# A change to a kernel

A Trainium2 kernel in Tile. Each change is traced through the code before it is run; then its result is given, and at the end why.

## The reference

~~~python
import math
import jax, jax.numpy as jnp
from jax import lax
import numpy as np
D_MODEL = 1024
BATCH = 1
SEQ = 1024
DEPTH = 2
N_MIXERS = 2
GRID_W = 64
Q_BLOCK = 128
EPS = 1e-6
A_HEAD_DIM = 64
A_N_HEADS = D_MODEL // (2 * A_HEAD_DIM)
A_ROT = A_HEAD_DIM // 4
ROPE_THETA_1D = 500000.0
B_HEAD_DIM = 128
B_N_HEADS = D_MODEL // B_HEAD_DIM
B_N_KV = max(1, B_N_HEADS // 4)
B_GROUP = B_N_HEADS // B_N_KV
ROPE_THETA_AXIAL = 10000.0
D_FF = -(-8 * D_MODEL // (3 * 256)) * 256
N_A_LAYERS = (DEPTH + 1) // 2
N_B_LAYERS = DEPTH // 2
kernel_name = "hybrid_diffattn_axialgqa_adaln_encoder"
def rmsnorm(x, g):
    xf = x.astype(jnp.float32)
    y = xf * lax.rsqrt(jnp.mean(xf * xf, axis=-1, keepdims=True) + EPS)
    return (y * g.astype(jnp.float32)).astype(x.dtype)
def rope_angles(pos, dim, theta):
    half = dim // 2
    freqs = theta ** (-jnp.arange(half, dtype=jnp.float32) / half)
    ang = pos.astype(jnp.float32)[:, None] * freqs[None, :]
    return jnp.cos(ang), jnp.sin(ang)
def apply_rope(x, cos, sin):
    shape = (1, x.shape[1]) + (1,) * (x.ndim - 3) + (cos.shape[-1],)
    c = cos.reshape(shape).astype(x.dtype)
    s = sin.reshape(shape).astype(x.dtype)
    x1, x2 = jnp.split(x, 2, axis=-1)
    return jnp.concatenate([x1 * c - x2 * s, x2 * c + x1 * s], axis=-1)
def lambda_init_fn(layer_idx):
    return 0.8 - 0.6 * math.exp(-0.3 * layer_idx)
def diff_attention(h, w_qkv, w_o, lq1, lk1, lq2, lk2, subln_g, lam_init, cos, sin):
    B_, S, _ = h.shape
    qkv = h @ w_qkv
    q, k, v = jnp.split(qkv, 3, axis=-1)
    q = q.reshape(B_, S, A_N_HEADS, 2, A_HEAD_DIM)
    k = k.reshape(B_, S, A_N_HEADS, 2, A_HEAD_DIM)
    v = v.reshape(B_, S, A_N_HEADS, 2 * A_HEAD_DIM)
    q = jnp.concatenate([apply_rope(q[..., :A_ROT], cos, sin), q[..., A_ROT:]], axis=-1)
    k = jnp.concatenate([apply_rope(k[..., :A_ROT], cos, sin), k[..., A_ROT:]], axis=-1)
    q = q * (A_HEAD_DIM ** -0.5)
    lam = (jnp.exp(jnp.sum(lq1.astype(jnp.float32) * lk1.astype(jnp.float32)))
           - jnp.exp(jnp.sum(lq2.astype(jnp.float32) * lk2.astype(jnp.float32)))
           + lam_init)
    nb = S // Q_BLOCK
    qb = q.reshape(B_, nb, Q_BLOCK, A_N_HEADS, 2, A_HEAD_DIM).transpose(1, 0, 2, 3, 4, 5)
    def block(qi):
        s = jnp.einsum('bqhcd,bkhcd->bhcqk', qi, k).astype(jnp.float32)
        p = jax.nn.softmax(s, axis=-1)
        w = (p[:, :, 0] - lam * p[:, :, 1]).astype(v.dtype)
        return jnp.einsum('bhqk,bkhe->bqhe', w, v)
    o = lax.map(block, qb)
    o = o.transpose(1, 0, 2, 3, 4).reshape(B_, S, A_N_HEADS, 2 * A_HEAD_DIM)
    o = rmsnorm(o, subln_g) * (1.0 - lam_init)
    return o.reshape(B_, S, A_N_HEADS * 2 * A_HEAD_DIM) @ w_o
def axial_gqa(h, w_qkv, w_o, qnorm_g, knorm_g, cos_r, sin_r, cos_c, sin_c):
    B_, S, _ = h.shape
    qkv = h @ w_qkv
    nq = B_N_HEADS * B_HEAD_DIM
    nkv = B_N_KV * B_HEAD_DIM
    q = qkv[..., :nq].reshape(B_, S, B_N_HEADS, B_HEAD_DIM)
    k = qkv[..., nq:nq + nkv].reshape(B_, S, B_N_KV, B_HEAD_DIM)
    v = qkv[..., nq + nkv:].reshape(B_, S, B_N_KV, B_HEAD_DIM)
    q = rmsnorm(q, qnorm_g)
    k = rmsnorm(k, knorm_g)
    half = B_HEAD_DIM // 2
    q = jnp.concatenate([apply_rope(q[..., :half], cos_r, sin_r), apply_rope(q[..., half:], cos_c, sin_c)], axis=-1)
    k = jnp.concatenate([apply_rope(k[..., :half], cos_r, sin_r), apply_rope(k[..., half:], cos_c, sin_c)], axis=-1)
    q = (q * (B_HEAD_DIM ** -0.5)).reshape(B_, S, B_N_KV, B_GROUP, B_HEAD_DIM)
    nb = S // Q_BLOCK
    qb = q.reshape(B_, nb, Q_BLOCK, B_N_KV, B_GROUP, B_HEAD_DIM).transpose(1, 0, 2, 3, 4, 5)
    def block(qi):
        s = jnp.einsum('bqhgd,bkhd->bhgqk', qi, k).astype(jnp.float32)
        p = jax.nn.softmax(s, axis=-1).astype(v.dtype)
        return jnp.einsum('bhgqk,bkhd->bqhgd', p, v)
    o = lax.map(block, qb)
    o = o.transpose(1, 0, 2, 3, 4, 5).reshape(B_, S, nq)
    return o @ w_o
def swiglu(h, w_in, w_out):
    gate, up = jnp.split(h @ w_in, 2, axis=-1)
    return (jax.nn.silu(gate) * up) @ w_out
def setup_inputs(seed: int = 0) -> dict:
    key = jax.random.key(seed)
    ks = jax.random.split(key, 24)
    f32 = jnp.float32
    D = D_MODEL
    nrm = lambda k, shape, s: jax.random.normal(k, shape, f32) * s
    b_qkv_out = B_N_HEADS * B_HEAD_DIM + 2 * B_N_KV * B_HEAD_DIM
    return {
        "x": nrm(ks[0], (BATCH, SEQ, D), 1.0),
        "c": nrm(ks[1], (BATCH, D), 1.0),
        "ada_w": nrm(ks[2], (DEPTH, D, 6 * D), 0.5 * D ** -0.5),
        "ada_b": nrm(ks[3], (DEPTH, 6 * D), 0.01),
        "norm1_g": 1.0 + nrm(ks[4], (DEPTH, D), 0.02),
        "norm2_g": 1.0 + nrm(ks[5], (DEPTH, D), 0.02),
        "a_w_qkv": nrm(ks[6], (N_A_LAYERS, D, 3 * D), D ** -0.5),
        "a_w_o": nrm(ks[7], (N_A_LAYERS, D, D), D ** -0.5),
        "a_lam_q1": nrm(ks[8], (N_A_LAYERS, A_HEAD_DIM), 0.1),
        "a_lam_k1": nrm(ks[9], (N_A_LAYERS, A_HEAD_DIM), 0.1),
        "a_lam_q2": nrm(ks[10], (N_A_LAYERS, A_HEAD_DIM), 0.1),
        "a_lam_k2": nrm(ks[11], (N_A_LAYERS, A_HEAD_DIM), 0.1),
        "a_subln_g": 1.0 + nrm(ks[12], (N_A_LAYERS, 2 * A_HEAD_DIM), 0.02),
        "b_w_qkv": nrm(ks[13], (N_B_LAYERS, D, b_qkv_out), D ** -0.5),
        "b_w_o": nrm(ks[14], (N_B_LAYERS, B_N_HEADS * B_HEAD_DIM, D), (B_N_HEADS * B_HEAD_DIM) ** -0.5),
        "b_qnorm_g": 1.0 + nrm(ks[15], (N_B_LAYERS, B_HEAD_DIM), 0.02),
        "b_knorm_g": 1.0 + nrm(ks[16], (N_B_LAYERS, B_HEAD_DIM), 0.02),
        "f_w_in": nrm(ks[17], (DEPTH, D, 2 * D_FF), D ** -0.5),
        "f_w_out": nrm(ks[18], (DEPTH, D_FF, D), D_FF ** -0.5),
        "final_g": 1.0 + nrm(ks[19], (D,), 0.02),
    }
def reference(x, c, ada_w, ada_b, norm1_g, norm2_g, a_w_qkv, a_w_o, a_lam_q1, a_lam_k1,
              a_lam_q2, a_lam_k2, a_subln_g, b_w_qkv, b_w_o, b_qnorm_g, b_knorm_g,
              f_w_in, f_w_out, final_g):
    S = x.shape[1]
    rows = S // GRID_W
    t = jnp.arange(S, dtype=jnp.int32)
    row_pos = jnp.broadcast_to(jnp.arange(rows, dtype=jnp.int32)[:, None], (rows, GRID_W)).reshape(S)
    col_pos = jnp.broadcast_to(jnp.arange(GRID_W, dtype=jnp.int32)[None, :], (rows, GRID_W)).reshape(S)
    cos_a, sin_a = rope_angles(t, A_ROT, ROPE_THETA_1D)
    cos_r, sin_r = rope_angles(row_pos, B_HEAD_DIM // 2, ROPE_THETA_AXIAL)
    cos_c, sin_c = rope_angles(col_pos, B_HEAD_DIM // 2, ROPE_THETA_AXIAL)
    cond = jax.nn.silu(c)
    for i in range(DEPTH):
        mod = (cond @ ada_w[i] + ada_b[i])[:, None, :]
        shift1, scale1, gate1, shift2, scale2, gate2 = jnp.split(mod, 6, axis=-1)
        h = rmsnorm(x, norm1_g[i]) * (1.0 + scale1) + shift1
        j = i // N_MIXERS
        if i % N_MIXERS == 0:
            y = diff_attention(h, a_w_qkv[j], a_w_o[j], a_lam_q1[j], a_lam_k1[j],
                               a_lam_q2[j], a_lam_k2[j], a_subln_g[j],
                               lambda_init_fn(i), cos_a, sin_a)
        else:
            y = axial_gqa(h, b_w_qkv[j], b_w_o[j], b_qnorm_g[j], b_knorm_g[j],
                          cos_r, sin_r, cos_c, sin_c)
        x = x + gate1 * y
        h = rmsnorm(x, norm2_g[i]) * (1.0 + scale2) + shift2
        x = x + gate2 * swiglu(h, f_w_in[i], f_w_out[i])
    return rmsnorm(x, final_g)
_drawn_inputs = setup_inputs
def setup_inputs(seed=0):
    import zlib
    import numpy as np
    out = dict(_drawn_inputs(seed))
    spreads = {}
    factors = {'ada_b': 3.309,
     'norm1_g': 8.0,
     'norm2_g': 6.912,
     'a_lam_q1': 6.535,
     'a_lam_k1': 8.0,
     'a_lam_q2': 64.0,
     'a_subln_g': 8.0,
     'b_qnorm_g': 8.0,
     'b_knorm_g': 8.0,
     'final_g': 8.307,
     'a_lam_k2': 8.0}
    for name, (base, spread) in spreads.items():
        noise = np.random.default_rng([zlib.crc32(name.encode()), seed]).standard_normal(out[name].shape)
        drawn = base * np.exp(spread * noise) if base else spread * noise
        out[name] = __import__('jax').numpy.asarray(drawn.astype(out[name].dtype))
    for name, factor in factors.items():
        out[name] = (out[name] * factor).astype(out[name].dtype)
    return out
~~~

## The kernel

This version passes the check below. Parts that the changes do not touch are left out, as marked.

~~~python
import numpy as np
import concourse.bass as bass
import concourse.tile as tile
from concourse import mybir
from concourse.masks import make_identity
F32 = mybir.dt.float32
F32R = mybir.dt.float32r
AF = mybir.ActivationFunctionType
ALU = mybir.AluOpType
AX = mybir.AxisListType
P = 128
S = 1024
D = 1024
KT = 8
# ... lines 15 to 21 stand in the diff
PSUM = bass.MemoryType.PSUM
C_ADAB = 0
C_N1 = 96
C_N2 = 112
C_FG = 128
C_C = 136
# ... lines 28 to 34 left out
class Trunk:
    def __init__(self, tc, a, out):
        self.tc, self.nc, self.a, self.out = tc, tc.nc, a, out
        self.cnt = 0
        self.wlo = None
# ... lines 40 to 42 left out
    def t(self, pool, tag, shape=None, dt=F32):
        return pool.tile(list(shape or [P, S]), dt, tag=tag, name=self.nm(tag))
    def hslot(self, dt=F32R):
        return self.t(self.hp, "h", [P, CH], dt)
    def hpair(self):
        return (self.hslot(), self.hslot())
    def bank(self, tag):
        return self.t(self.banks[tag], tag, [P, CH])
    def weights(self, src, n=S, dst=None, raw=None):
        nc = self.nc
        if raw is None:
            raw = self.t(self.wp, "wraw")
        nc.sync.dma_start(out=raw[:, :n], in_=src)
        if dst is None:
            dst = self.t(self.wp, "whi", dt=F32R), self.t(self.wp, "wlo", dt=F32R)
        hi, lo = dst
        with self.tc.high_priority(offset=WAHEAD):
            self.split(hi[:, :n], lo[:, :n], raw[:, :n], self.wlo)
        return hi, lo
    def split(self, hi, lo, src, eng=None):
        self.nc.scalar.copy(out=hi, in_=src)
        (eng or self.nc.vector).tensor_tensor(out=lo, in0=src, in1=hi.bitcast(F32), op=ALU.subtract)
    def mm3(self, ps, w, xs, n, w0=0, first=True, last=True):
        whi, wlo = w
        mm = self.nc.tensor.matmul
        for k in range(n):
            ws = slice((w0 + k) * P, (w0 + k + 1) * P)
            xh, xl = xs[k]
            mm(ps, lhsT=whi[:, ws], rhs=xh, start=first and k == 0, stop=False)
            mm(ps, lhsT=whi[:, ws], rhs=xl, start=False, stop=False)
            mm(ps, lhsT=wlo[:, ws], rhs=xh, start=False, stop=last and k == n - 1)
    def ada_steps(self, layer, j, dst, pool, tag, apool):
        nc = self.nc
        box = {}
        def step(kt):
            w = self.t(pool, tag)
            nc.sync.dma_start(out=w, in_=self.a["ada_w"][layer, kt * P:(kt + 1) * P, j * D:(j + 1) * D])
            if kt == 0:
                box["acc"] = self.t(apool, "acc")
            if pool is self.wp:
                dst = box["acc"] if kt == 0 else w
                nc.scalar.activation(out=dst, in_=w, func=AF.Copy, scale=self.cond[:, kt:kt + 1])
                if kt:
                    nc.gpsimd.tensor_tensor(out=box["acc"], in0=box["acc"], in1=w, op=ALU.add)
            else:
                self.ada_acc(box["acc"], w, kt)
        def fin():
            ps = self.bank("M")
# ... lines 91 to 96 stand in the diff
            self.nc.vector.tensor_scalar(out=acc, in0=w, scalar1=sc, scalar2=None, op0=ALU.mult)
        else:
            self.nc.vector.scalar_tensor_tensor(out=acc, in0=w, scalar=sc, in1=acc, op0=ALU.mult, op1=ALU.add)
    def ada_out(self, ps, dst, layer, j, d0, n):
        b = C_ADAB + layer * 48 + j * 8 + d0
        self.nc.vector.tensor_tensor(out=dst[:, d0:d0 + n], in0=ps[:, :n], in1=self.sm[:, b:b + n], op=ALU.add)
    def make_a(self, dst, g_col, scale):
# ... lines 104 to 110 stand in the diff
        else:
            (eng or nc.gpsimd).tensor_tensor(out=box["sq"][:, :n], in0=box["sq"][:, :n], in1=sq[:, :n], op=ALU.add)
    def rowsum(self, ps, sq, n=4):
        for i in range(n):
            self.nc.tensor.matmul(ps[:, i:i + 1], lhsT=sq[:, i * P:(i + 1) * P], rhs=self.ones[:, 0:1], start=True, stop=True)
    def bcast(self, ps, r, n=4):
        nc = self.nc
        hi = self.t(self.sp, "rhi", [P, 4], F32R)
        lo = self.t(self.sp, "rlo", [P, 4], F32R)
        nc.vector.tensor_copy(out=hi[:, :n], in_=r)
        nc.vector.tensor_tensor(out=lo[:, :n], in0=r, in1=hi[:, :n].bitcast(F32), op=ALU.subtract)
        for i in range(n):
            o = ps[:, i * P:(i + 1) * P]
            nc.tensor.matmul(o, lhsT=hi[:, i:i + 1].to_broadcast([P, P]), rhs=self.identr, start=True, stop=False)
            nc.tensor.matmul(o, lhsT=lo[:, i:i + 1].to_broadcast([P, P]), rhs=self.identr, start=False, stop=True)
    def norm_rb(self, sq, n=4):
        nc = self.nc
        ps = self.bank("A")
        self.rowsum(ps, sq, n)
        v = self.t(self.sp, "v8", [P, 4])
        nc.vector.tensor_scalar(out=v[:, :n], in0=ps[:, :n], scalar1=1.0 / D, scalar2=EPS, op0=ALU.mult, op1=ALU.add)
        r = self.t(self.sp, "r8", [P, 4])
        nc.gpsimd.tensor_tensor(out=r[:, :n], in0=v[:, :n], in1=self.nhalf[:, :n], op=ALU.pow)
        self.bcast(ps, r[:, :n], n)
        return ps
# ... lines 136 to 142 stand in the diff
            nc.scalar.activation(out=hi, in_=u, func=AF.Identity, bias=b, scale=1.0)
            nc.vector.scalar_tensor_tensor(out=lo, in0=u, scalar=b, in1=hi.bitcast(F32), op0=ALU.add, op1=ALU.subtract)
        return [lambda d=d: step(d) for d in range(KT)]
    def rope(self, pool, tag, z, cos, sin, mask, out, eng=None):
        nc = self.nc
        sh = self.t(pool, tag)
        nc.vector.stream_shuffle(sh, z, mask)
        eng = eng or nc.vector
        nc.gpsimd.tensor_tensor(out=z, in0=z, in1=cos, op=ALU.mult)
        eng.tensor_tensor(out=sh, in0=sh, in1=sin, op=ALU.mult)
        eng.tensor_tensor(out=out, in0=z, in1=sh, op=ALU.add)
# ... lines 154 to 160 left out
    def pack_q(self, q):
        nc = self.nc
        r = []
        for c in range(2):
            ts_ = [self.hslot(), self.hslot()]
            for m in range(2):
                a, b = (slice(0, 64), slice(64, P)) if m == 0 else (slice(64, P), slice(0, 64))
                src = q[a, c * CH:(c + 1) * CH]
# ... lines 169 to 172 left out
    def pack_k(self, k):
        nc = self.nc
        r = []
        for c in range(2):
            lo = self.hslot()
            ts_ = [self.hslot(), self.hslot()]
            for m in range(2):
                a, b = (slice(0, 64), slice(64, P)) if m == 0 else (slice(64, P), slice(0, 64))
                src = k[a, c * CH:(c + 1) * CH]
# ... lines 182 to 186 left out
    def v_natural(self, vp, vt):
        nc = self.nc
        hi = self.t(vp, "v", dt=F32R)
        lo = self.t(vp, "v", dt=F32R)
        for half in range(2):
# ... lines 192 to 195 left out
            cs = slice(half * CH, half * CH + CH)
# ... lines 197 to 200 left out
    def p_transpose(self, w, pt, qb):
        nc = self.nc
        for half in range(2):
# ... lines 204 to 207 left out
            src = ps.rearrange("p (a b) -> p a b", a=4)
            hi, lo = pt[half]
            self.split(hi[:, :, qb * P:(qb + 1) * P], lo[:, :, qb * P:(qb + 1) * P], src)
    def av(self, v, pt, ps):
        mm = self.nc.tensor.matmul
        vh, vl = v
        for k in range(KT):
            ks = slice(k * P, (k + 1) * P)
            hi, lo = pt[k // 4][0][:, k % 4, :], pt[k // 4][1][:, k % 4, :]
# ... lines 217 to 219 left out
    def attention(self, units, fills, part1, part2, after, depth=2):
        st = [part1(*un) for un in units[:depth]]
        late = None
        for i, un in enumerate(units):
            if i + depth < len(units):
                st.append(part1(*units[i + depth]))
            if late:
                after(*late)
                late = None
            part2(*un, st.pop(0))
            for f in fills[i]:
                f()
            if un == (7, 7):
                self.wo.load(6)
            if un[1] % 2 == 1:
                late = un
        after(*late)
# ... lines 237 to 249 stand in the diff
            self.ident = cp.tile([P, P], F32, name="ident")
            make_identity(nc, self.ident)
            self.identr = cp.tile([P, P], F32R, name="identr")
            nc.vector.tensor_copy(out=self.identr, in_=self.ident)
            self.ones = cp.tile([P, 1], F32, name="ones")
            nc.vector.memset(self.ones, 1.0)
            self.nhalf = cp.tile([P, 8], F32, name="nhalf")
            nc.vector.memset(self.nhalf, -0.5)
            self.cond = cp.tile([P, 8], F32, name="cond")
            nc.scalar.activation(out=self.cond, in_=sm[:, C_C:C_C + 8], func=AF.Silu)
            self.mods = [[cp.tile([P, 8], F32, name=f"mod{i}_{j}") for j in range(6)] for i in range(2)]
# ... lines 261 to 270 stand in the diff
    def start(self):
        nc, a = self.nc, self.a
        m, av = self.mods[0], self.avec[0][0]
        hs = [[None] * KT, [None] * KT]
        S0, S1 = self.t(self.pss, "S"), self.t(self.pss, "S")
        accs = [[S0[:, :CH], S0[:, CH:]], [S1[:, :CH], S1[:, CH:]], [self.bank("T"), None]]
        with self.tc.tile_pool(name="st", bufs=2) as st, self.tc.tile_pool(name="stx", bufs=4) as stx, \
                self.tc.tile_pool(name="stw", bufs=1) as stw, \
                self.tc.tile_pool(name="sta", bufs=4) as sta:
            xs = [[None] * KT, [None] * KT]
            aq = {}
            def load_x(c):
                rows = []
                for i in range(4 * c, 4 * c + 4):
                    x = self.t(stx, "x0")
                    nc.sync.dma_start(out=x, in_=a["x"][i * P:(i + 1) * P, :])
                    sq = self.t(st, "sq")
# ... lines 288 to 302 left out
            def load_ada(q):
                for j in (1, 0):
                    aq[q, j] = w = self.t(sta, "aq", [P, 8, 256])
                    c0 = j * D + q * 256
# ... lines 307 to 351 left out
        self.w0 = ws[2]
        return hs, accs
    def lam(self, tp):
        nc, cp, sm = self.nc, self.cp, self.sm
        raw = self.t(tp, "tmp")
# ... lines 357 to 377 left out
    def layer0_attn(self, hs, tiles, od):
        nc, tc, a = self.nc, self.tc, self.a
        m = self.mods[0]
        self.wlo = nc.gpsimd
        with tc.tile_pool(name="a_tab", bufs=1, reuse_waits="tile") as tab, \
                tc.tile_pool(name="a_v", bufs=2, reuse_waits="tile") as vp, \
                tc.tile_pool(name="a_tmp", bufs=3, reuse_waits="tile") as tp, \
                tc.tile_pool(name="a_e", bufs=5, reuse_waits="tile") as ep, \
                tc.tile_pool(name="a_p", bufs=6, reuse_waits="tile") as pp:
# ... lines 387 to 397 left out
            def qkv_steps(h):
                box = {}
                def mm(i, c):
# ... lines 401 to 406 left out
                    if c == 1:
                        if i < 2:
                            rope_fin(h, i, box["z"])
                        else:
                            vt[h] = box["z"]
                return [lambda i=i, c=c: mm(i, c) for i in range(3) for c in range(2)]
            for i in range(3):
                z = self.t(tp, "tmp") if i < 2 else self.t(tab, "vz")
                for c in range(2):
                    if tiles[i][c] is None:
                        tiles[i][c] = self.bank("M")
                        self.mm3(tiles[i][c], self.w0, hs[c], KT)
                    evac(i, z, c, tiles[i][c])
                if i < 2:
                    rope_fin(0, i, z)
                else:
# ... lines 423 to 435 stand in the diff
            units = [(h, u) for h in range(8) for u in range(8)]
            pts, s4 = {}, {}
            def part1(h, u):
                if u % 4 == 0:
                    s4[h, u // 4] = self.t(self.sp, "s4", [P, 4])
# ... lines 441 to 445 left out
            def after(h, u):
                if u % 4 == 1:
                    pts["a"] = self.bank("A")
# ... lines 449 to 482 left out
        with self.tc.high_priority(offset=SAHEAD):
# ... lines 484 to 488 left out
        nc, sp = self.nc, self.sp
        o = self.t(tp, "tmp")
        nc.scalar.copy(out=o[:, :CH], in_=ps)
# ... lines 492 to 509 left out
    def layer1_attn(self, hs, od, xsrc):
        nc, tc, a = self.nc, self.tc, self.a
        m = self.mods[1]
        with tc.tile_pool(name="b_tab", bufs=1, reuse_waits="tile") as tab, \
                tc.tile_pool(name="b_v", bufs=2, reuse_waits="tile") as vp, \
                tc.tile_pool(name="b_tmp", bufs=4, reuse_waits="tile") as tp, \
                tc.tile_pool(name="b_e", bufs=3, reuse_waits="tile") as ep, \
                tc.tile_pool(name="b_p", bufs=6, reuse_waits="tile") as pp:
# ... lines 518 to 521 left out
            def steps(idx, kind, n, reload=False, bank=None):
# ... lines 523 to 543 left out
                def fin():
                    if kind == "v":
                        vt[n] = box["z"]
                        return
                    ps = self.bank("M")
                    self.rowsum(ps, box["sq"], 8)
                    ss = self.t(self.sp, "qss", [P, 8])
                    nc.vector.tensor_scalar(out=ss, in0=ps[:, :8], scalar1=1.0 / 128, scalar2=EPS, op0=ALU.mult, op1=ALU.add)
                    r = self.t(self.sp, "qr", [P, 8])
                    nc.gpsimd.tensor_tensor(out=r, in0=ss, in1=self.nhalf, op=ALU.pow)
                    q = box["sq"]
                    self.rope(ep, "e", box["z"], cos, sin, SH_B, q)
                    if kind == "k":
                        for c in range(2):
                            rb = self.bank("M")
                            self.bcast(rb, r[:, c * 4:c * 4 + 4])
                            cs = slice(c * CH, c * CH + CH)
                            nc.vector.tensor_tensor(out=q[:, cs], in0=q[:, cs], in1=rb, op=ALU.mult)
                        ks[n] = self.split_halves(q)
                    else:
                        nc.vector.tensor_scalar(out=r, in0=r, scalar1=128.0 ** -0.5, scalar2=None, op0=ALU.mult)
                        qs[n] = (self.split_halves(q), r)
                return [lambda: mm(0), lambda: mm(1)]
            S0 = self.t(self.pss, "S")
            S1 = self.t(self.pss, "S")
            half = lambda t: lambda c: t[:, c * CH:(c + 1) * CH]
            first = [steps(8, "k", 0, True, half(S0)), steps(0, "q", 0, True, half(S1)),
                     steps(10, "v", 0, True, lambda c: self.bank("T"))]
            for c in range(2):
                for s in first:
                    s[c]()
            vs[0] = self.v_natural(vp, vt[0])
            q = {h: steps(h, "q", h) for h in range(1, 8)}
            k1, v1 = steps(9, "k", 1), steps(11, "v", 1)
            wo = self.wo = OutProj(self, a["woB"], od, xsrc, m[2])
            proj = q[1] + q[2] + q[3] + k1 + q[4] + v1 + q[5] + q[6] + q[7]
# ... lines 580 to 585 stand in the diff
            units = [(h, u) for h in range(8) for u in range(8)]
            pts = {}
            def part1(h, u):
                return self.gqa_scores(qs[h], ks[h // 4], u, ep)
            def part2(h, u, w):
                if u % 2 == 0:
                    pts[0] = self.p_tiles(pp)
                self.p_transpose(w, pts[0], u % 2)
            def after(h, u):
                if u % 4 == 1:
                    pts["a"] = self.bank("A")
                ps = pts["a"]
                self.av(vs[h // 4], pts[0], ps[:, (u // 2 % 2) * 256:][:, :256])
# ... lines 599 to 608 left out
    def gqa_scores(self, q, k, u, ep):
# ... lines 610 to 613 left out
        ps = self.t(self.pss, "S")
        for n in range(2):
            ns = slice(n * CH, n * CH + CH)
# ... lines 617 to 620 left out
        mx = self.t(self.sp, "mx", [P, 1])
        e = self.t(ep, "e")
        sm = self.t(self.sp, "sum1", [P, 1])
        with self.tc.high_priority(offset=SAHEAD):
            nc.vector.tensor_reduce(out=mx, in_=ps, op=ALU.max, axis=AX.X, negate=True)
            nc.vector.tensor_tensor(out=mx, in0=mx, in1=r, op=ALU.mult)
            nc.scalar.activation(out=e, in_=ps, func=AF.Exp, bias=mx, scale=r, accum_out=sm)
# ... lines 628 to 726 stand in the diff
        self.tr, self.w, self.od, self.xsrc, self.gate = tr, w, od, xsrc, gate
        self.xs = [[None] * KT, [None] * KT]
        self.os = [[None] * 8, [None] * 8]
    def store(self, h, c, o):
        tr = self.tr
        if h < 7:
            tr.nc.sync.dma_start(out=self.od[h, :, c * CH:(c + 1) * CH], in_=o)
        else:
            self.os[c][h] = tr.hpair()
            tr.split(*self.os[c][h], o)
    def load(self, h):
        tr = self.tr
        f = tr.t(tr.wp, "wraw")
        tr.nc.sync.dma_start(out=f, in_=self.od[h])
# ... lines 741 to 743 left out
    def acc(self, w, c, d, h0, n):
        tr = self.tr
        ps = tr.bank("M" if h0 == 0 else ("T", "T", "M")[d % 3])
        tr.mm3(ps, w, self.os[c][h0:h0 + n], n)
        x = self.xs[c][d]
        tr.nc.vector.scalar_tensor_tensor(out=x, in0=ps, scalar=self.gate[:, d:d + 1], in1=x, op0=ALU.mult, op1=ALU.add)
    def part_a(self):
        tr = self.tr
        def step(d, c):
            if c == 0:
                if d == 0:
                    for h in range(4):
                        self.load(h)
                if d in (2, 3):
                    self.load(d + 2)
                self.wa = tr.weights(self.w[d, :, :CH], CH)
            self.xs[c][d] = tr.hslot(F32)
# ... lines 761 to 773 stand in the diff
            tr.norm_acc(npool, self.xs[c][d], d, box)
            if todo:
                todo.pop(0)()
        return box["sq"]
def _tiles(w):
    k, n = w.shape
    return w.reshape(k // P, P, n // P, P).transpose(2, 1, 0, 3).reshape(n // P, P, k)
def _rope_tables():
    f32 = np.float32
    def angles(pos, half, theta):
        freqs = (f32(theta) ** (-np.arange(half, dtype=f32) / f32(half))).astype(f32)
        ang = pos.astype(f32)[:, None] * freqs[None, :]
        return np.cos(ang).astype(f32).T, np.sin(ang).astype(f32).T
# ... lines 787 to 796 left out
    for half, pos in ((0, t // 64), (1, t % 64)):
# ... lines 798 to 807 left out
    for half in range(2):
# ... lines 809 to 812 left out
def _pack(inputs):
    g = {k: np.asarray(v) for k, v in inputs.items()}
    f32 = np.float32
    arr = {}
    arr["xT"] = g["x"][0].T.reshape(KT, P, S)
    arr["x"] = g["x"][0]
    arr["ada_w"] = g["ada_w"]
    wa = _tiles(g["a_w_qkv"][0])
    arr["wqkvA"] = wa.reshape(3, 8, P, D).transpose(1, 0, 2, 3).reshape(24, P, D)
    arr["woA"] = _tiles(g["a_w_o"][0])
    perm = _perm_b()
    wb = _tiles(g["b_w_qkv"][0]).reshape(12, P, KT, P).copy()
    wb[:10] = wb[:10][..., perm]
    arr["wqkvB"] = wb.reshape(12, P, D)
# ... lines 827 to 833 stand in the diff
    col = lambda v: v.reshape(-1, P).T
    sm[:, C_ADAB:C_ADAB + 96] = col(g["ada_b"])
    sm[:, C_N1:C_N1 + 16] = col(g["norm1_g"])
    sm[:, C_N2:C_N2 + 16] = col(g["norm2_g"])
    sm[:, C_FG:C_FG + 8] = col(g["final_g"])
    sm[:, C_C:C_C + 8] = col(g["c"][0])
    sm[:, C_SUB] = g["a_subln_g"][0]
    sm[:, C_QG] = g["b_qnorm_g"][0][perm]
    sm[:, C_KG] = g["b_knorm_g"][0][perm]
    arr["small"] = sm
    lv = [g[n][0] for n in ("a_lam_q1", "a_lam_k1", "a_lam_q2", "a_lam_k2")]
    arr["lamv"] = np.broadcast_to(np.concatenate(lv)[None, :], (P, 256))
# ... lines 846 to 858 left out
~~~

## The check

Each version is built for the chip and then run in the instruction-level simulator with its race detector on. The run must end, and the outputs must be finite and agree with the reference within bounds. A version can fail by a data race, a semaphore race, a deadlock, NaN or inf, wrong values, a read of memory that it has not written, or a refusal by the build. The simulator fills memory that was never written with NaN and refuses most reads of bytes that still belong to an earlier tile. Tile gives a tile its slot at its first write; tiles of one tag take their slots in the order in which the code first writes them, while other ready work may be reordered; a deadlock over slots is found when the kernel is built.

## Change 1, to the kernel above

~~~diff
--- before.py
+++ after.py
@@ -15,7 +15,11 @@
 NF = 22
 CH = 512
 EPS = 1e-6
-WAHEAD = 150
+WAHEAD = 60
+FT = 8
+LEAD = 2
+RP = 4
+RAW = 5
 SAHEAD = 60
 L1_STEP = 2.6
 FMAX = 3.40281e38
@@ -91,6 +95,23 @@
             self.rowsum(ps, box["acc"], 8)
             self.ada_out(ps, dst, layer, j, 0, 8)
         return [lambda kt=kt: step(kt) for kt in range(8)] + [fin]
+    def ada_half(self, layer, j, dst, pool, half):
+        nc = self.nc
+        box = {}
+        c0 = j * D + half * CH
+        def step(kt):
+            w = self.w_tile(self.a["ada_w"][layer, kt * P:(kt + 1) * P, c0:c0 + CH])
+            if kt == 0:
+                box["acc"] = self.t(pool, "acc", [P, CH])
+            acc = box["acc"]
+            nc.scalar.activation(out=w if kt else acc, in_=w, func=AF.Copy, scale=self.cond[:, kt:kt + 1])
+            if kt:
+                nc.gpsimd.tensor_tensor(out=acc, in0=acc, in1=w, op=ALU.add)
+        def fin():
+            ps = self.bank("M")
+            self.rowsum(ps, box["acc"], 4)
+            self.ada_out(ps, dst, layer, j, 4 * half, 4)
+        return [lambda kt=kt: step(kt) for kt in range(8)] + [fin]
     def ada_acc(self, acc, w, kt):
         sc = self.cond[:, kt:kt + 1]
         if kt == 0:
@@ -104,7 +125,7 @@
         self.nc.vector.scalar_tensor_tensor(out=dst, in0=scale, scalar=1.0, in1=g_col, op0=ALU.add, op1=ALU.mult)
     def norm_acc(self, pool, x, d, box, eng=None, n=CH):
         nc = self.nc
-        sq = self.t(pool, "sq" if d else "sqa", [P, CH])
+        sq = self.t(pool, "ft", [P, CH])
         nc.scalar.activation(out=sq[:, :n], in_=x, func=AF.Square)
         if d == 0:
             box["sq"] = sq
@@ -136,7 +157,7 @@
     def norm_apply(self, pool, xs, rb, av, bv, hs):
         nc = self.nc
         def step(d):
-            u = self.t(pool, "nt", [P, CH])
+            u = self.t(pool, "ft", [P, CH])
             b = bv[:, d:d + 1]
             nc.vector.scalar_tensor_tensor(out=u, in0=xs[d], scalar=av[:, d:d + 1], in1=rb, op0=ALU.mult, op1=ALU.mult)
             hi, lo = hs[d] = self.hpair()
@@ -237,13 +258,12 @@
     def run(self):
         tc, nc, a = self.tc, self.nc, self.a
         with tc.tile_pool(name="cp", bufs=1) as cp, tc.tile_pool(name="sp", bufs=2) as sp, \
-                tc.tile_pool(name="wp", bufs=2) as wp, \
                 tc.tile_pool(name="hp", bufs=50) as hp, \
                 tc.tile_pool(name="pss", bufs=2, space=PSUM) as pss, \
                 tc.tile_pool(name="pst", bufs=2, space=PSUM) as pst, \
                 tc.tile_pool(name="psa", bufs=1, space=PSUM) as psa, \
                 tc.tile_pool(name="psm", bufs=1, space=PSUM) as psm:
-            self.cp, self.sp, self.wp, self.hp, self.pss = cp, sp, wp, hp, pss
+            self.cp, self.sp, self.hp, self.pss = cp, sp, hp, pss
             self.banks = {"T": pst, "A": psa, "M": psm}
             sm = self.sm = cp.tile([P, C_END], F32, name="sm")
             nc.sync.dma_start(out=sm, in_=a["small"])
@@ -261,10 +281,12 @@
             self.avec = [[cp.tile([P, 8], F32, name=f"a{i}_{j}") for j in range(2)] for i in range(2)]
             o_dram = [self.dram(f"o{i}") for i in range(2)]
             x_dram = self.dram("xs")
-            hs, proj0 = self.start()
-            ow = self.layer0_attn(hs, proj0, o_dram[0])
+            with tc.tile_pool(name="wp0", bufs=2) as self.wp:
+                hs, proj0 = self.start()
+                ow = self.layer0_attn(hs, proj0, o_dram[0])
             hs = self.ffn(0, ow, x_dram)
-            ow = self.layer1_attn(hs, o_dram[1], x_dram)
+            with tc.tile_pool(name="wp1", bufs=2, reuse_waits="tile") as self.wp:
+                ow = self.layer1_attn(hs, o_dram[1], x_dram)
             self.ffn(1, ow, None)
     def dram(self, name):
         return self.tc.dram_tile([KT, P, S], F32, name=name)
@@ -423,13 +445,13 @@
                     vt[0] = z
             vs = {0: self.v_natural(vp, vt[0])}
             ada = []
-            for j in (2, 4, 3):
+            for j in (2, 4, 3, 5):
                 ada += self.ada_steps(0, j, m[j], self.wp, "wraw", tab)
             fills = []
             wo = self.wo = OutProj(self, a["woA"], od, a["xT"], m[2])
             for h in range(8):
                 f = qkv_steps(h + 1) if h < 7 else wo.part_a()
-                e = ada[h * 4:(h + 1) * 4]
+                e = ada[h * 36 // 7:(h + 1) * 36 // 7]
                 for u in range(8):
                     n, k = len(f), len(e)
                     fills.append(f[-(-u * n // 8):-(-(u + 1) * n // 8)] + e[u * k // 8:(u + 1) * k // 8])
@@ -580,6 +602,11 @@
             fills = [[] for _ in range(64)]
             for i, f in enumerate(proj):
                 fills[int(i * L1_STEP)].append(f)
+            ada = []
+            for j in (2, 4, 3, 5):
+                ada += self.ada_steps(1, j, m[j], self.wp, "wraw", tab)
+            for i, f in enumerate(ada):
+                fills[4 + i * 44 // 36].append(f)
             p0 = int(17 * L1_STEP) + 1
             for i, f in enumerate(wo.part_a()):
                 fills[p0 + i * (64 - p0) // 16].append(f)
@@ -628,99 +655,231 @@
             nc.vector.reciprocal(out=sm, in_=sm)
         nc.gpsimd.tensor_scalar(out=e, in0=e, scalar1=sm, scalar2=0.0, op0=ALU.mult, op1=ALU.add)
         return e
+    def norm_parts(self, ft, bslot, tmp, xs, rb, av, bv, c, h0, ops):
+        nc = self.nc
+        h1 = {}
+        def h_of(d, h):
+            u = self.t(ft, "ft", [P, CH])
+            nc.vector.scalar_tensor_tensor(out=u, in0=xs[d], scalar=av[:, d:d + 1], in1=rb, op0=ALU.mult, op1=ALU.mult)
+            nc.scalar.activation(out=h, in_=u, func=AF.Identity, bias=bv[:, d:d + 1], scale=1.0)
+            return h
+        def put(i, f, eng=None):
+            hi, lo = bslot(), bslot()
+            self.split(hi, lo, f, eng)
+            ops[i].append((hi, lo))
+        def comb(i, a, b, op, eng=None, eng2=None):
+            t = self.t(ft, "ft", [P, CH])
+            (eng or nc.vector).tensor_tensor(out=t, in0=a, in1=b, op=op)
+            return lambda: put(i, t, eng2)
+        def step0(d):
+            h0[d] = h_of(d, bslot(F32))
+            if d < 4:
+                put(2, h0[d])
+            else:
+                comb(4, h0[d], h0[d - 4], ALU.subtract)()
+        def step1(d):
+            e, f = h_of(d, self.t(ft, "ft", [P, CH])), h_of(d + 4, tmp())
+            comb(3, e, f, ALU.subtract)()
+            put(5, f)
+            comb(6, h0[d], e, ALU.add, nc.gpsimd, nc.gpsimd)()
+            h1[d] = f
+        def step2(d):
+            f = h1[d]
+            p1 = comb(1, h0[d], f, ALU.add, nc.gpsimd)
+            p7 = comb(7, h0[d + 4], f, ALU.add)
+            p1()
+            p7()
+        if c == 0:
+            return [lambda d=d: step0(d) for d in (0, 4, 1, 5, 2, 6, 3, 7)]
+        return [lambda d=d: step1(d) for d in range(4)] + [lambda d=d: step2(d) for d in range(4)]
+    def w_tile(self, src):
+        raw = self.t(self.rw, "raw", [P, CH])
+        self.nc.sync.dma_start(out=raw, in_=src)
+        return raw
+    def w_pair(self):
+        return self.t(self.rp, "whi", [P, CH], F32R), self.t(self.rp, "wlo", [P, CH], F32R)
+    def w_split(self, src):
+        hi, lo = self.w_pair()
+        raw = self.w_tile(src)
+        with self.tc.high_priority(offset=WAHEAD):
+            self.split(hi, lo, raw)
+        return hi, lo
+    def w_operands(self, layer, f):
+        raw = {}
+        def blk(i, j):
+            if (i, j) not in raw:
+                raw[i, j] = self.w_tile(self.a["w_in"][layer, 2 * f + i - 1, :, (j - 1) * CH:j * CH])
+            return raw[i, j]
+        comb = {1: (1, 1, 2, 2, ALU.add, False), 2: (2, 1, 2, 2, ALU.add, True), 5: (1, 1, 1, 2, ALU.add, False),
+                6: (2, 1, 1, 1, ALU.subtract, False), 7: (1, 2, 2, 2, ALU.subtract, True)}
+        def get(i):
+            hi, lo = self.w_pair()
+            if i in comb:
+                a, b, c, d, op, last = comb[i]
+                x, y = blk(a, b), blk(c, d)
+                t = x if last else y if i == 6 else self.t(self.rw, "raw", [P, CH])
+                with self.tc.high_priority(offset=WAHEAD):
+                    self.nc.gpsimd.tensor_tensor(out=t, in0=x, in1=y, op=op)
+                    self.split(hi, lo, t)
+            else:
+                x = blk(*{3: (1, 1), 4: (2, 2), 8: (1, 2), 9: (2, 1)}[i])
+                with self.tc.high_priority(offset=WAHEAD):
+                    self.split(hi, lo, x)
+            return hi, lo
+        return get
     def ffn(self, layer, wo, xdst):
         nc, tc, a = self.nc, self.tc, self.a
         m = self.mods[layer]
         gate2 = m[5]
-        groups = [range(0, 6), range(6, 12), range(12, 17), range(17, 22)]
-        with tc.tile_pool(name="n1", bufs=2, reuse_waits="tile") as npool, \
-                tc.tile_pool(name="gp", bufs=24, reuse_waits="tile") as gp, \
-                tc.tile_pool(name="gf", bufs=2, reuse_waits="tile") as gfp, \
-                tc.tile_pool(name="gfa", bufs=1, reuse_waits="tile") as gfa, \
-                tc.tile_pool(name="aw", bufs=2, reuse_waits="tile") as awp:
+        with tc.tile_pool(name="hb", bufs=22, reuse_waits="tile") as hb, \
+                tc.tile_pool(name="gp", bufs=8, reuse_waits="tile") as gp, \
+                tc.tile_pool(name="aa", bufs=1, reuse_waits="tile") as aa, \
+                tc.tile_pool(name="rw", bufs=RAW, reuse_waits="tile") as rw, \
+                tc.tile_pool(name="rp", bufs=RP, reuse_waits="tile") as rp, \
+                tc.tile_pool(name="ft", bufs=FT, reuse_waits="tile") as ft:
+            self.rp, self.rw = rp, rw
             self.make_a(self.avec[layer][1], self.sm[:, C_N2 + layer * 8:C_N2 + layer * 8 + 8], m[4])
-            hs = [None, None]
             xs = wo.xs
-            hs = [[None] * KT, [None] * KT]
+            cnt = [0, 0]
+            def wslot():
+                cnt[0] += 1
+                return self.t(gp, "g", [P, CH], F32R) if cnt[0] <= 8 else self.t(hb, "hb", [P, CH], F32R)
+            def bslot(dt=F32R):
+                cnt[1] += 1
+                n = cnt[1]
+                return self.hslot(dt) if n <= 18 or 24 < n <= 40 or 56 < n <= 62 else self.t(hb, "hb", [P, CH], dt)
+            ops = {i: [] for i in range(1, 8)}
+            h0 = {}
             todo = []
             for c in range(2):
-                sq = wo.part_b(npool, gp, c, todo)
-                todo = self.norm_apply(npool, xs[c], self.norm_rb(sq), self.avec[layer][1], m[3], hs[c])
+                sq = wo.part_b(ft, wslot, c, todo)
+                todo = self.norm_parts(ft, bslot, lambda: self.t(gp, "g", [P, CH]), xs[c], self.norm_rb(sq), self.avec[layer][1], m[3], c, h0, ops)
+            for s in todo[:4]:
+                s()
+            late = todo[4:]
+            ada = []
+            if layer == 0:
+                for i, j in ((1, 1), (1, 0)):
+                    for half in range(2):
+                        ada += self.ada_half(i, j, self.mods[i][j], aa, half)
+            gs = [[], []]
+            unit = {}
+            tt = nc.vector.tensor_tensor
+            f_tile = lambda: self.t(ft, "ft", [P, CH])
+            flip = [0]
+            def prod(i, get):
+                n = flip[0] % 7
+                flip[0] += 1
+                if n < 4:
+                    if n % 2 == 0:
+                        unit["S"] = self.t(self.pss, "S")
+                    ps = unit["S"][:, n % 2 * CH:(n % 2 + 1) * CH]
+                else:
+                    ps = self.bank("TTA"[n - 4])
+                self.mm3(ps, get(i), ops[i], 4)
+                return ps
+            def add(t, ps):
+                tt(out=t, in0=t, in1=ps, op=ALU.add)
+            def plain(f, c):
+                get = self.w_operands(layer, f)
+                ps = self.t(self.pss, "S")
+                for h, (i, j) in enumerate((((5, 2), (8, 4)), ((2, 2), (4, 4))) if c == 0 else (((5, 5), (3, 3)), ((2, 5), (9, 3)))):
+                    o = ps[:, h * CH:(h + 1) * CH]
+                    self.mm3(o, get(i[0]), ops[i[1]], 4, last=False)
+                    self.mm3(o, get(j[0]), ops[j[1]], 4, first=False)
+                g = f_tile()
+                nc.scalar.activation(out=g, in_=ps[:, :CH], func=AF.Silu)
+                glu(c, g, ps[:, CH:])
+            def glu(c, x, y):
+                hi, lo = self.t(gp, "g", [P, CH], F32R), self.t(gp, "g", [P, CH], F32R)
+                tt(out=x, in0=x, in1=y, op=ALU.mult)
+                self.split(hi, lo, x)
+                gs[c].append((hi, lo))
+            def fast(f, mid):
+                get = self.w_operands(layer, f)
+                gate1, up1, gate0, up0 = (f_tile() for _ in range(4))
+                nc.scalar.copy(out=gate1, in_=prod(3, get))
+                p = prod(1, get)
+                nc.scalar.copy(out=gate0, in_=p)
+                tt(out=up1, in0=gate1, in1=p, op=ALU.add)
+                mid()
+                p = prod(5, get)
+                tt(out=gate0, in0=gate0, in1=p, op=ALU.subtract)
+                add(gate1, p)
+                nc.scalar.activation(out=gate1, in_=gate1, func=AF.Silu)
+                add(up1, prod(6, get))
+                if ada:
+                    ada.pop(0)()
+                add(gate0, prod(7, get))
+                p = prod(2, get)
+                tt(out=up1, in0=up1, in1=p, op=ALU.subtract)
+                nc.scalar.copy(out=up0, in_=p)
+                p = prod(4, get)
+                add(gate0, p)
+                add(up0, p)
+                if ada:
+                    ada.pop(0)()
+                nc.scalar.activation(out=gate0, in_=gate0, func=AF.Silu)
+                glu(1, gate1, up1)
+                glu(0, gate0, up0)
+            def w_out(p, h):
+                return self.w_split(a["w_out"][layer, p, h])
+            def out(p):
+                cur = [gs[0][:], gs[1][:]]
+                gs[0].clear(), gs[1].clear()
+                def go():
+                    for h in range(4):
+                        w = w_out(p, h)
+                        for d in (2 * h, 2 * h + 1):
+                            for c in range(2):
+                                self.ffn_out(w, cur[c], d, gate2, xs[c][d])
+                return go
+            for c in range(2):
+                for f in range(LEAD):
+                    plain(f, c)
+                if c == 0:
+                    for s in late:
+                        s()
+            pend = out(0)
+            for f in range(LEAD, NF - 1):
+                fast(f, pend or (lambda: None))
+                pend = out(f // 2) if f % 2 else None
+            for c in range(2):
+                plain(NF - 1, c)
+            if layer == 0:
+                self.make_a(self.avec[1][0], self.sm[:, C_N1 + 8:C_N1 + 16], self.mods[1][1])
+            hn = [[None] * KT, [None] * KT]
+            todo = [lambda: None] * KT
+            ws = [w_out(NF // 2 - 1, h) for h in range(4)]
+            parts = [(0, 0, CH), (1, 0, CH)] if layer == 0 else [(0, 0, CH), (1, 0, CH // 2), (1, CH // 2, CH)]
+            for c, n0, n1 in parts:
+                box = {}
+                n = n1 - n0
+                xc = [x[:, n0:n1] for x in xs[c]]
+                gc = [(hi[:, n0:n1], lo[:, n0:n1]) for hi, lo in gs[c]]
+                cs = slice(c * CH + n0, c * CH + n1)
+                for d in range(KT):
+                    self.ffn_out(ws[d // 2], gc, d, gate2, xc[d], n)
+                    if layer == 0:
+                        nc.sync.dma_start(out=xdst[d, :, cs], in_=xc[d])
+                    self.norm_acc(ft, xc[d], d, box, nc.vector if layer and d == KT - 1 else None, n)
+                    if todo:
+                        todo.pop(0)()
+                rb = self.norm_rb(box["sq"], n // P)
+                if layer == 0:
+                    todo = self.norm_apply(ft, xs[c], rb, self.avec[1][0], self.mods[1][0], hn[c])
+                else:
+                    todo = [lambda d=d, n=n, cs=cs, rb=rb, x=xc[d]: self.final(ft, x, rb, d, n, cs) for d in range(KT)]
             for s in todo:
                 s()
-            ada = []
-            if layer == 0:
-                for i, j in ((0, 5), (1, 1), (1, 0), (1, 2), (1, 4), (1, 3), (1, 5)):
-                    ada += self.ada_steps(i, j, self.mods[i][j], awp, "aw", gfa)
-            na = 0
-            for gi, fs in enumerate(groups):
-                gs = [[], []]
-                lead = 2 if gi == 0 else 0
-                for c in range(2 if lead else 0):
-                    for f in fs[:lead]:
-                        self.ffn_in(layer, f, c, self.w_in(layer, f), hs, gs, gp, gfp)
-                for f in fs[lead:]:
-                    w = self.w_in(layer, f)
-                    for c in range(2):
-                        self.ffn_in(layer, f, c, w, hs, gs, gp, gfp)
-                    want = min((f + 1) * len(ada) // 20, len(ada))
-                    while na < want:
-                        ada[na]()
-                        na += 1
-                last = gi == len(groups) - 1
-                src = lambda d: self.weights(a["w_out"][layer, d, :, fs[0] * P:(fs[-1] + 1) * P], len(fs) * P)
-                if not last:
-                    for d in range(KT):
-                        w = src(d)
-                        for c in range(2):
-                            self.ffn_out(w, gs[c], d, gate2, xs[c][d])
-                    continue
-                if layer == 0:
-                    self.make_a(self.avec[1][0], self.sm[:, C_N1 + 8:C_N1 + 16], self.mods[1][1])
-                hn = [[None] * KT, [None] * KT]
-                todo = [lambda: None] * KT
-                parts = [(0, 0, CH), (1, 0, CH)] if layer == 0 else [(0, 0, CH), (1, 0, CH // 2), (1, CH // 2, CH)]
-                for c, n0, n1 in parts:
-                    box = {}
-                    n = n1 - n0
-                    xc = [x[:, n0:n1] for x in xs[c]]
-                    gc = [(hi[:, n0:n1], lo[:, n0:n1]) for hi, lo in gs[c]]
-                    cs = slice(c * CH + n0, c * CH + n1)
-                    for d in range(KT):
-                        self.ffn_out(src(d), gc, d, gate2, xc[d], n)
-                        if layer == 0:
-                            nc.sync.dma_start(out=xdst[d, :, cs], in_=xc[d])
-                        self.norm_acc(npool, xc[d], d, box, nc.vector if layer and d == KT - 1 else None, n)
-                        if todo:
-                            todo.pop(0)()
-                    rb = self.norm_rb(box["sq"], n // P)
-                    if layer == 0:
-                        todo = self.norm_apply(npool, xs[c], rb, self.avec[1][0], self.mods[1][0], hn[c])
-                    else:
-                        todo = [lambda d=d, n=n, cs=cs, rb=rb, x=xc[d]: self.final(npool, x, rb, d, n, cs) for d in range(KT)]
-                for s in todo:
-                    s()
         return hn
     def final(self, pool, x, rb, d, n, cs):
-        t = self.t(pool, "nt", [P, CH])
+        t = self.t(pool, "ft", [P, CH])
         self.nc.vector.scalar_tensor_tensor(out=t[:, :n], in0=x, scalar=self.sm[:, C_FG + d:C_FG + d + 1], in1=rb[:, :n], op0=ALU.mult, op1=ALU.mult)
         self.nc.sync.dma_start(out=self.out[d, :, cs], in_=t[:, :n])
-    def w_in(self, layer, f):
-        return [self.weights(self.a["w_in"][layer, 2 * f + i]) for i in range(2)]
-    def ffn_in(self, layer, f, c, w, hs, gs, gp, gfp):
-        nc = self.nc
-        ps = self.t(self.pss, "S")
-        for i in range(2):
-            self.mm3(ps[:, i * CH:(i + 1) * CH], w[i], hs[c], KT)
-        g = self.t(gfp, "gf", [P, CH])
-        hi, lo = self.t(gp, "g", [P, CH], F32R), self.t(gp, "g", [P, CH], F32R)
-        nc.scalar.activation(out=g, in_=ps[:, :CH], func=AF.Silu)
-        nc.vector.tensor_tensor(out=g, in0=g, in1=ps[:, CH:], op=ALU.mult)
-        self.split(hi, lo, g)
-        gs[c].append((hi, lo))
     def ffn_out(self, w, gs, d, gate2, x, n=CH):
         ps = self.bank(("T", "T", "M")[d % 3])[:, :n]
-        self.mm3(ps, w, gs, len(gs))
+        self.mm3(ps, w, gs, 2, w0=d % 2 * 2)
         self.nc.vector.scalar_tensor_tensor(out=x, in0=ps, scalar=gate2[:, d:d + 1], in1=x, op0=ALU.mult, op1=ALU.add)
 class OutProj:
     def __init__(self, tr, w, od, xsrc, gate):
@@ -761,13 +920,16 @@
             tr.nc.sync.dma_start(out=self.xs[c][d], in_=self.xsrc[d, :, c * CH:(c + 1) * CH])
             self.acc(self.wa, c, d, 0, 4)
         return [lambda d=d, c=c: step(d, c) for d in range(KT) for c in range(2)]
-    def part_b(self, npool, gp, c, todo):
+    def part_b(self, npool, slot, c, todo):
         tr = self.tr
         if c == 0:
             self.ws = []
             for d in range(KT):
-                dst = tr.t(gp, "g", [P, CH], F32R), tr.t(gp, "g", [P, CH], F32R)
-                self.ws.append(tr.weights(self.w[d, :, CH:], CH, dst))
+                dst = slot(), slot()
+                raw = tr.w_tile(self.w[d, :, CH:])
+                with tr.tc.high_priority(offset=WAHEAD):
+                    tr.split(*dst, raw)
+                self.ws.append(dst)
         box = {}
         for d in range(KT):
             self.acc(self.ws[d], c, d, 4, 4)
@@ -827,7 +989,8 @@
     arr["woB"] = _tiles(g["b_w_o"][0])
     wi = np.stack([_tiles(g["f_w_in"][i]) for i in range(2)])
     arr["w_in"] = wi.reshape(2, 2, NF, P, D).transpose(0, 2, 1, 3, 4).reshape(2, 2 * NF, P, D)
-    arr["w_out"] = np.stack([_tiles(g["f_w_out"][i]) for i in range(2)])
+    wo = np.stack([_tiles(g["f_w_out"][i]) for i in range(2)]).reshape(2, 4, 2, P, NF // 2, 2 * P)
+    arr["w_out"] = wo.transpose(0, 4, 1, 3, 2, 5).reshape(2, NF // 2, 4, P, CH)
     ta, tb = _rope_tables()
     arr["ropeA"], arr["ropeB"] = ta, tb
     sm = np.zeros((P, C_END), f32)
~~~

### Trace

1. Hunks in order.
- `WAHEAD` becomes 60; `FT`, `LEAD`, `RP`, `RAW` are new.
- `ada_half` is new: half-width modulation sums in tag `acc`, bank M.
- `norm_acc`, `norm_apply` and `final` move to tag `ft`.
- `run` splits `wp` into `wp0` and `wp1`, closed before each `ffn`.
- Layer 0 attention gains j=5 in its fills; layer 1 gains 36 modulation steps.
- `norm_parts`, `w_tile`, `w_pair`, `w_split` and `w_operands` are new, and `ffn` is rewritten around a seven-product 2x2 scheme.
- `ffn_out` takes two k tiles at `w0=d % 2 * 2`.
- `part_b` takes `slot`; `_pack` reorders `w_out`.

2. Operands of the activations. Let W11, W12 be the gate row's K halves, W21, W22 the up row's; H11, H21 the K halves at c=0, and H12, H22 at c=1. `step0` gives ops[2]=H11 and ops[4]=H21-H11. `step1` gives ops[3]=H12-H22, ops[5]=H22, ops[6]=H11+H12. `step2` gives ops[1]=H11+H22 and ops[7]=H21+H22. Each list has four entries, d=0..3 in order, so `mm3(..., 4)` fits.

3. Does `fast` recombine correctly? Product order is 3,1,5,6,7,2,4. gate1 = M3+M5. gate0 = M1-M5+M7+M4. up1 = M3+M1+M6-M2. up0 = M2+M4. These are Strassen's four results, given M6=(W21-W11)(H11+H12) and M7=(W12-W22)(H21+H22), which `comb` supplies.

4. Weight tiles are cached by `if (i, j) not in raw`, and some sums are written in place: `t = x if last else y if i == 6 else ...`. Does `fast` read a destroyed block? Product 6 overwrites W11, whose uses 3, 1 and 5 came earlier. Product 7 overwrites W12, last needed by 5. Product 2 overwrites W21, last needed by 6. Product 4 reads W22, which nothing overwrote. The order in `fast` keeps every block intact while it is needed.

5. The same cache under `plain`, c=0: pairs `((5, 2), (8, 4)), ((2, 2), (4, 4))`. get(5) uses a fresh tile, get(8) reads W12, get(2) overwrites W21 with W21+W22, get(4) reads W22. Gate = (W11+W12)H11 + W12(H21-H11), right. Up = (W21+W22)H11 + W22(H21-H11), right. Nothing reads W21 after get(2).

6. `plain`, c=1: pairs `((5, 5), (3, 3)), ((2, 5), (9, 3))`. Gate: get(5) in a fresh tile, get(3) reads an intact W11, giving W12·H22 + W11·H12. Up: get(2) has `last` True, so x=blk(2,1) and t=x; GpSimd writes W21+W22 over the tile cached as raw[2, 1]. Next get(9) calls `blk(*{... 9: (2, 1)}[i])`; the key is present, so no new DMA is made, and the split reads that same tile.

7. Could reordering let get(9)'s split see the old W21? Its read is traced after the in-place write on the same tile, so the tracked read-after-write dependence holds it behind; `high_priority` alters order among ready work only. Is `get` fresh between calls? `get = self.w_operands(layer, f)` makes a new `raw` once per plain call, and get(2) and get(9) share it. So up at c=1 = (W21+W22)H22 + (W21+W22)(H12-H22) = (W21+W22)H12, where W21·H12 + W22·H22 is wanted. It is finite and wrong.

8. Extent: f=0, f=1 (`range(LEAD)`) and f=21 (`plain(NF - 1, c)`), in both layers, for tokens 512 to 1023. That is 3 of 22 blocks of up with half its K sum taken against the wrong activations, an error of the size of the value itself. norm2_g is scaled by 6.912, so the FFN contribution is large and the error is far above rounding.

9. Does something stop the build first? Slots of `hb` (22): weights take 8, bslots 19..24 take 6, 41..48 take 8, total 22. Bslots 49..56 follow the release of the 8 weight tiles, and 63, 64 follow h0[3] and h0[7]. The 50 slots of `hp`: xs 16, os 32, so 2 spare plus 16 from os[0] make the 18 of step0; os[1] gives the next 16; the six late ones reuse h0[0],[4],[1],[5],[2],[6], whose combs precede the puts. No cycle appears.

10. `gp` (8): four f tiles are kept by tmp() while `plain` c=0 writes four g tiles, 8 in all; step2 runs in `late` and frees four before c=1 writes its four. Then out(0) runs in f=2's `mid`, ahead of its `glu`. `rw` (5): `fast` needs six, but the product-1 sum tile is released after its own split, so the sixth can go in. `rp` pairs are released by their matmuls. Modulation steps in layer 0: 36, against 19·2=38 pops, so all run.

11. Space in `ffn`: hp 102400, hb 45056, gp 16384, aa 2048, rw 10240, rp 16384, ft 16384 make 208896 bytes. The limit is about 208 KiB, leaving about 3,900 bytes for `cp` and `sp`. Printed constants: two 512-byte identities, sm of roughly 600 bytes, 12 mods and 4 avec at 32 each, ones, nhalf and cond, about 2.3 KB; printed `sp` tags are under 1 KB. It appears to fit; a few constants are in lines left out.

12. PSUM: prods 0..3 take halves of S (one bank each), then T, T, A; `ffn_out` uses T, T, M and `ada_half` uses M. Adds read at most one PSUM input. GpSimd operands in `comb`, `put` and `get` are all SBUF tiles. `w_out` packed as (2, 11, 4, P, 2·256) matches `w0=d % 2 * 2` with two k tiles. These hold.

13. Weighing: the slot and space checks show no build failure, though space is tight on partly unseen constants. The overwritten W21 in `plain` at c=1 is certain on every schedule, with properly ordered accesses, so no race or NaN comes of it. The forecast is finite outputs that disagree with the reference.

Verdict before the run: it gives wrong values (chance of passing: 3 in 100).

### Result

The version gave wrong values.

~~~text
output 0 (1, 1024, 1024): relative error 4.366e-01 (under 2e-2 is asked for); farthest at (0, 815, 358): 37.853477478027344 for -9.063711166381836
~~~

## Trying a fix

Steps 6 to 8 found this fault. The message's relative error 4.366e-01 against 2e-2, farthest at token 815 of the affected half 512 to 1023, is get(9) splitting the overwritten W21. The repair is to call get(9) before get(2) in `plain` at c=1; `fast` already orders its calls safely.

~~~diff
--- before.py
+++ after.py
@@ -784,5 +784,5 @@
                 get = self.w_operands(layer, f)
                 ps = self.t(self.pss, "S")
-                for h, (i, j) in enumerate((((5, 2), (8, 4)), ((2, 2), (4, 4))) if c == 0 else (((5, 5), (3, 3)), ((2, 5), (9, 3)))):
+                for h, (i, j) in enumerate((((5, 2), (8, 4)), ((2, 2), (4, 4))) if c == 0 else (((5, 5), (3, 3)), ((9, 3), (2, 5)))):
                     o = ps[:, h * CH:(h + 1) * CH]
                     self.mm3(o, get(i[0]), ops[i[1]], 4, last=False)
~~~

With get(9) first, its split reads W21, and the in-place sum of get(2) waits for that read. Up becomes W21(H12-H22) + (W21+W22)H22, which is W21·H12 + W22·H22. Both products still accumulate in one bank, with `first` and `last` placed by position. A plain call still needs five raw tiles and four pairs, and space is unchanged. The remaining risk is a second numeric slip hidden by this error, but the Strassen terms, modulation columns and `w_out` packing recount correctly. Chance of passing: 94 in 100.

The patched version passed the check.

The run confirms that the new order in `plain` gives values within bounds, with no build refusal and no race; the patched version was not run on a chip. The patch cures the fault. It adds no copy and no extra tile, and it gives up no part of the change. No other place needs it: `fast` and `plain` at c == 0 read each cached block before its overwriting sum or not again.

## Why change 1 failed

The rule that decides the case comes from the code: a cached block may be overwritten only by its last user. Tracked order cannot enforce that, because it keeps the traced order of the write and the read, and here the traced order was itself wrong. A chip would be harmed too, since the accesses are ordered and the arithmetic is at fault (not run there). Before the change `w_in` loaded and split each row whole, with no sums formed in place.

The trace in hindsight. Steps 6 and 7 decided it, and no other fault showed once the patched version ran. The recount agrees: 3 of 22 blocks, 208896 bytes with about 3,900 left, 64 bslots, 36 modulation steps against 38 pops. The results settle the doubts of steps 9 to 11 for the build and the simulator: both versions built and ran to the end, so neither slots nor space stopped them. Step 11 rested partly on constants in left-out lines. The passing run also bears out the recombination of step 3 and the packing of step 12 within the check's bounds.

To carry over. When weight sums are formed in place over cached blocks, list for every call order, not only the main one, which later `get` still reads the block that a "last" sum overwrites. Then work out the recombined product by hand for each order.
